# A change to a kernel

A Trainium2 kernel in Tile. Each change is traced through the code before it is run; then its result is given, and at the end why.

## The inputs

From the reference program:

~~~python
D_MODEL = 1024
BATCH = 1
SEQ = 2048
DEPTH = 2
GRID_W = 64
CHUNK = 128
Q_BLOCK = 128
D_A = D_MODEL // 2
H_A = 8
HD_A = D_A // H_A
D_B = D_MODEL // 2
HEAD_DIM = 64
H_B = D_B // HEAD_DIM
KV_HEADS = 2
Q_PER_KV = H_B // KV_HEADS
D_KV = KV_HEADS * HEAD_DIM
ROPE_AXIS_DIM = HEAD_DIM // 2
ROPE_THETA = 10000.0
EPS = 1e-6
SPLITS = (D_A, D_A, D_A, D_B, D_KV, D_KV, D_B)
D_IN = sum(SPLITS)
D_MIX = D_A + D_B
kernel_name = "hybrid_gmlp_axial_gqa_encoder"
_drawn_inputs = setup_inputs
def setup_inputs(seed: int = 0) -> dict:
    key = jax.random.key(seed)
    ks = jax.random.split(key, 12)
    f32 = jnp.float32
    x = jax.random.normal(ks[0], (BATCH, SEQ, D_MODEL), f32)
    w_in = jax.random.normal(ks[1], (DEPTH, D_MODEL, D_IN), f32) * D_MODEL ** -0.5
    w_out = jax.random.normal(ks[2], (DEPTH, D_MIX, D_MODEL), f32) * D_MIX ** -0.5
    pre_g = 1.0 + 0.05 * jax.random.normal(ks[3], (DEPTH, D_MODEL), f32)
    post_g = 1.0 + 0.05 * jax.random.normal(ks[4], (DEPTH, D_MODEL), f32)
    ln_a_g = 1.0 + 0.05 * jax.random.normal(ks[5], (DEPTH, D_A), f32)
    ln_a_b = 0.02 * jax.random.normal(ks[6], (DEPTH, D_A), f32)
    spatial_w = jax.random.normal(ks[7], (DEPTH, H_A, CHUNK, CHUNK), f32) * CHUNK ** -0.5
    spatial_b = 1.0 + 0.05 * jax.random.normal(ks[8], (DEPTH, H_A, CHUNK), f32)
    q_norm_g = 1.0 + 0.05 * jax.random.normal(ks[9], (DEPTH, HEAD_DIM), f32)
    k_norm_g = 1.0 + 0.05 * jax.random.normal(ks[10], (DEPTH, HEAD_DIM), f32)
    return {"x": x, "w_in": w_in, "w_out": w_out, "pre_g": pre_g, "post_g": post_g,
            "ln_a_g": ln_a_g, "ln_a_b": ln_a_b, "spatial_w": spatial_w, "spatial_b": spatial_b,
            "q_norm_g": q_norm_g, "k_norm_g": k_norm_g}
def setup_inputs(seed=0):
    import zlib
    import numpy as np
    out = dict(_drawn_inputs(seed))
    spreads = {}
    factors = {'ln_a_b': 3.579, 'q_norm_g': 8.0, 'k_norm_g': 8.0}
    for name, (base, spread) in spreads.items():
        noise = np.random.default_rng([zlib.crc32(name.encode()), seed]).standard_normal(out[name].shape)
        drawn = base * np.exp(spread * noise) if base else spread * noise
        out[name] = __import__('jax').numpy.asarray(drawn.astype(out[name].dtype))
    for name, factor in factors.items():
        out[name] = (out[name] * factor).astype(out[name].dtype)
    return out
~~~

## The kernel

This version passes the check below. Parts that the changes do not touch are left out, as marked.

~~~python
from contextlib import ExitStack
import concourse.bass as bass
import concourse.tile as tile
from concourse import bass_utils, mybir
from concourse.bass import ds, ts
from concourse.masks import make_identity
from concourse._compat import with_exitstack
F32 = mybir.dt.float32
F32R = mybir.dt.float32r
F16 = mybir.dt.float16
I32 = mybir.dt.int32
AF = mybir.ActivationFunctionType
ALU = mybir.AluOpType
AX = mybir.AxisListType
PSUM = bass.MemoryType.PSUM
DRAM = bass.MemoryType.DRAM
P = 128
D = 1024
ND = D // P
GRP = 512
TPG = GRP // P
NH = 8
HD = 64
NKV = 2
EPS = 1e-6
WB = 256
VW = 2 * HD + 2
VN = 2 * HD + 1
C_U, C_VA, C_GA, C_Q, C_K, C_GB = 0, 512, 1024, 1536, 2048, 2304
RSQRT_MAGIC = float(0x5F3759DF)
# ... lines 31 to 33 left out
NORM_SCALE = -8192.0 / D ** 0.5
W_SPREAD = 2.0 ** -28
# ... lines 36 to 38 left out
def encoder(ctx: ExitStack, tc, x, w_in, w_out, pre_g, post_g, ln_a_g, ln_a_b,
# ... lines 40 to 44 left out
    NG = S // GRP
    HN = 2
    NQ = NH // NKV
    const = ctx.enter_context(tc.tile_pool(name="const", bufs=1))
# ... lines 49 to 52 left out
    lay = ctx.enter_context(tc.tile_pool(name="lay", bufs=1))
    small = ctx.enter_context(tc.tile_pool(name="small", bufs=2))
    psum = ctx.enter_context(tc.tile_pool(name="psum", bufs=1, space=PSUM))
    dram = ctx.enter_context(tc.tile_pool(name="dram", bufs=1, space=DRAM))
    def big_t(shape, name, dt=F32R):
        return big.tile(shape, dt, name=name, tag="big")
    def w_t(shape, name, dt=F32R):
        return wp.tile(shape, dt, name=name, tag="w")
    def f_t(name, n=GRP, dt=F32):
        return fp.tile([P, n], dt, name=name, tag="f")
    def row_t(name, shape=(P, D), dt=F32):
        return rowp.tile(list(shape), dt, name=name, tag="row")
    def ps_t(name):
        return psum.tile([P, GRP], F32, name=name, tag="ps", bufs=8)
# ... lines 67 to 71 left out
            def f(*args, **kw):
                return tc.keep_in_program_order(call(*args, **kw))
            return f
    PE, ACT, DVE, POOL = Pinned(nc.tensor), Pinned(nc.scalar), Pinned(nc.vector), Pinned(nc.gpsimd)
    SP = Pinned(nc.sync)
    ident = const.tile([P, P], F32, name="ident")
    make_identity(nc, ident)
    ones = const.tile([P, P], F32, name="ones")
    nc.vector.memset(ones, 1.0)
    ones1 = ones[0:1]
    junk = const.tile([P, GRP], mybir.dt.bfloat16, name="junk")
# ... lines 83 to 85 left out
    gb_d = [dram.tile([P, TPG, NH * HD], F32, name=f"gb_d{g}") for g in range(NG)]
# ... lines 87 to 94 left out
    def rsqrt_steps(ms, n, tag, v):
        y = small.tile([P, n], F32, name="rs_y", tag=f"rs_y{tag}")
        t = small.tile([P, n], F32, name="rs_t", tag=f"rs_t{tag}")
        steps = [lambda: v.tensor_scalar(y.bitcast(I32), ms.bitcast(I32), -0.5, RSQRT_MAGIC, ALU.mult, ALU.add)]
        for _ in range(3):
            steps += [lambda: v.tensor_tensor(t, y, y, ALU.mult),
                      lambda: v.scalar_tensor_tensor(t, t, -0.5, ms, ALU.mult, ALU.mult),
                      lambda: v.scalar_tensor_tensor(y, t, 1.5, y, ALU.add, ALU.mult)]
        return y, steps
    def rsqrt_row_steps(ss, z, tag, v, eps=D * EPS):
        m = small.tile([P, 1], F32, name="rs_m", tag=f"rs_m{tag}")
        t = small.tile([P, 1], F32, name="rs_t", tag=f"rs_t{tag}")
        steps = [lambda: v.tensor_scalar(m, ss[:, 0:1], ss[:, 1:2], eps, ALU.add, ALU.add),
                 lambda: v.tensor_scalar(z.bitcast(I32), m.bitcast(I32), -0.5, RSQRT_MAGIC, ALU.mult, ALU.add)]
        for c in (-3.0, -12.0, -768.0):
            steps += [lambda: v.tensor_scalar(t, z, z, m, ALU.mult, ALU.mult),
                      lambda c=c: v.tensor_scalar(z, t, c, z, ALU.add, ALU.mult)]
        return steps
    def rsqrt_rows(parts, v, eps=D * EPS):
        z, steps = rsqrt_rows_steps(parts, v, eps)
# ... lines 115 to 123 stand in the diff
            steps += [lambda: v.tensor_tensor(t, z, z, ALU.mult),
                      lambda: v.tensor_tensor(t, t, m, ALU.mult),
                      lambda c=c: v.scalar_tensor_tensor(z, t, c, z, ALU.add, ALU.mult)]
        return z, steps
    def rsqrt(ms, n, tag):
        y, steps = rsqrt_steps(ms, n, tag, nc.vector)
        for f in steps:
            f()
        return y
    def top_scale(e, total, v, top):
# ... lines 134 to 136 left out
        v.tensor_scalar(ei, ei, float(97 << 23), top, ALU.max, ALU.min)
    class Obj:
        pass
    class Background:
        def __init__(self):
            self.now = 0
            self.jobs = []
            self.most = 4
        def add(self, delay, f):
            self.jobs.append((self.now + delay, f))
            self.jobs.sort(key=lambda j: j[0])
        def tick(self):
            self.now += 1
            for _ in range(self.most):
                if self.jobs and self.jobs[0][0] <= self.now:
                    self.jobs.pop(0)[1]()
        def flush(self):
            while self.jobs:
                self.jobs.pop(0)[1]()
    bg = Background()
    turned = {}
    PASSES = ((0, 0), (0, 1), (1, 0))
    class Project:
        def __init__(self, l):
            self.l = l
            self.g_col = None
            self.opening = l == 0
        def norm_col(self):
            self.g_col = lay.tile([P, ND], F32, name="g_col")
            nc.sync.dma_start(self.g_col, pre_g[self.l].rearrange("(d p) -> p d", p=P))
        def norm_row(self):
            self.g_col = lay.tile([P, ND], F32, name="g_col")
            self.g_row = f_t("fa")[0:ND, 0:P]
            SP.dma_start(self.g_row, pre_g[self.l].rearrange("(d p) -> d p", p=P))
        def norm_turn(self):
            ps = ps_t("pt")
            PE.transpose(ps[:, 0:ND], self.g_row, ident[0:ND, 0:ND])
# ... lines 174 to 179 stand in the diff
                def load(i, raw=raw, c=C_GB + n * WB, queue=SP):
# ... lines 181 to 187 stand in the diff
            raw = big_t([P, 2, ND, WB], "w_big", F32)
            for n in range(2):
                self.fill_w(raw[:, n], [C_GB + n * WB])
            return [self.split_steps(w, raw[:, n]) for n, w in enumerate(self.w_first)]
        def columns(self):
            self.cols = lay.tile([P, 8], F32, name="cols")
            self.two, self.c, self.e, self.eps = [self.cols[:, i:i + 1] for i in range(4)]
            self.two_e, self.two_c = self.cols[:, 4:6], self.cols[:, 6:8]
            self.ysq = lay.tile([P, NG, 4], F32, name="ysq")
        def gains(self):
            l = self.l
            self.gain_q = lay.tile([P, 2, HD], F32, name="gain_q")
            self.gain_k = lay.tile([P, 2, HD], F32, name="gain_k")
# ... lines 201 to 206 left out
        def gain_steps(self, v):
            top = small.tile([P, 2], F32, name="g_top")
            e = small.tile([P, 1], F32, name="g_exp")
            inv = small.tile([P, 1], F32, name="g_inv")
# ... lines 211 to 224 left out
        def spatial_weights(self):
# ... lines 226 to 231 left out
            sq = small.tile([P, 4], F32, name="ws_sq", bufs=1)
            for hf in range(2):
                raw = f_t("fa")
# ... lines 235 to 243 left out
            def scale():
                nc.vector.tensor_scalar(sq[:, 2:3], sq[:, 0:1], sq[:, 1:2], W_SPREAD, ALU.add, ALU.mult)
                ps = ps_t("pe")
                PE.matmul(ps[:, 0:1], ones, sq[:, 2:3], start=True, stop=True)
                top_scale(sq[:, 2:3], ps[:, 0:1], nc.vector, float(157 << 23))
                nc.vector.tensor_scalar(sq[:, 3:4].bitcast(I32), sq[:, 2:3].bitcast(I32), -1.0, float(254 << 23),
                                        ALU.mult, ALU.add)
                nc.vector.tensor_scalar(self.lng, self.lng, sq[:, 3:4], 1.0 / V_SCALE, ALU.mult, ALU.mult)
            def split(hf):
                sl = slice(hf * GRP, (hf + 1) * GRP)
# ... lines 254 to 259 left out
            lnb = f_t("fb")
            nc.sync.dma_start(lnb, ln_a_b[l].partition_broadcast(P))
            sb = f_t("fc").rearrange("p (c i) -> p c i", c=4)
# ... lines 263 to 265 left out
            def bias():
                ps = ps_t("pt").rearrange("p (c i) -> p c i", c=4)
                for c in range(4):
                    for h in range(2):
                        e = (2 * c + h) * HD
                        PE.matmul(ps[h * HD:(h + 1) * HD, c], lnb[:, e:e + HD], wsT[:, 2 * e:2 * e + P],
                                  start=True, stop=True)
                nc.vector.tensor_tensor(self.zbias, ps, sb, ALU.add)
            bg.add(WS_DELAY + 14, bias)
        def load_w(self, cols):
            raw = w_t([P, ND, WB], "w_raw", F32)
            self.fill_w(raw, cols)
            return raw
        def fill_w(self, raw, cols):
            n = WB // len(cols)
# ... lines 281 to 311 stand in the diff
                ei = w.e.bitcast(I32)
# ... lines 313 to 333 stand in the diff
                    high(d)
                    low(d)
                return f
            w.high, w.low = high, low
            def rest():
                dve.tensor_scalar(inv.bitcast(I32), w.e.bitcast(I32), -1.0, float(254 << 23), ALU.mult, ALU.add)
                dve.tensor_scalar(w.u, inv, 1.0 / NORM_SCALE, None, ALU.mult)
                dve.tensor_scalar(w.hu, inv, 0.5 / NORM_SCALE, None, ALU.mult)
                dve.tensor_scalar(w.hu2, inv, inv, 0.5 / NORM_SCALE ** 2, ALU.mult, ALU.mult)
                dve.tensor_scalar(w.eps, w.e, w.e, EPS * NORM_SCALE ** 2, ALU.mult, ALU.mult)
                w.ready = True
            return [part(0), part(1), square, scale] + [piece(d) for d in range(ND)] + [rest]
        def split_w(self, raw, delay, pinned):
            w = Obj()
            steps = self.split_steps(w, raw, *((ACT, DVE) if pinned else (nc.scalar, nc.vector)))
            for f in steps[:3]:
                f()
            bg.add(delay, steps[3])
            for n, f in enumerate(steps[4:]):
                bg.add(delay + 2 + n, f)
            return w
        def hT_jobs(self, g):
            hT = big_t([P, 2, ND, GRP], "hT", F16)
# ... lines 357 to 359 left out
            parts = small.tile([P, TPG, 2], F32, name="ss_x", bufs=2)
            def load(j, queue=SP if self.l == 0 and g < 2 else nc.sync):
                if done:
                    src = h_d[(g - 1) * TPG + j]
                    xs[j] = xt = [f_t("x_h") for _ in range(2)]
                    for i in range(2):
                        nc.sync.dma_start(xt[i], src[:, i * GRP:(i + 1) * GRP])
                    return
                row = row_t("x_t")
                xs[j] = [row[:, 0:GRP], row[:, GRP:D]]
                queue.dma_start(row, x_src(self.l, g * TPG + j))
            def squares(j):
                junk = ps_t("sq")
                for i in range(2):
                    act.activation(junk, xs[j][i], AF.Square, accum_out=parts[:, j, i:i + 1])
            def scale(j, z):
                ACT.activation(xs[j][0], xs[j][0], AF.Copy, scale=z)
                POOL.tensor_scalar(xs[j][1], xs[j][1], z, None, ALU.mult)
            def chain(j):
                z = small.tile([P, 1], F32, name="rs_x", bufs=4)
                for f in rsqrt_row_steps(parts[:, j], z, "x", DVE):
                    f()
                return z
            def one(j):
                scale(j, chain(j))
            def chain_two(j):
                return rsqrt_rows(parts[:, j:j + 2], DVE)
            def two(j):
                z = chain_two(j)
                for n in range(2):
                    scale(j + n, z[:, n:n + 1])
            def turn(j, q):
                ps = ps_t("pt").rearrange("p (d t) -> p d t", d=4)
                for d in range(4):
                    PE.transpose(ps[:, d, :], xs[j][q][:, d * P:(d + 1) * P], ident)
                return ps
            turned[id(hT)] = set()
            def high(j, q, ps):
                ds4, sl = slice(4 * q, 4 * q + 4), slice(j * P, (j + 1) * P)
                act.copy(hT[:, 0, ds4, sl], ps)
            def low(j, q, ps):
                ds4, sl = slice(4 * q, 4 * q + 4), slice(j * P, (j + 1) * P)
                dve.tensor_tensor(hT[:, 1, ds4, sl], ps, hT[:, 0, ds4, sl], ALU.subtract)
                turned[id(hT)].add((j, q))
            def trans(j, q):
                def f():
                    ps = turn(j, q)
                    high(j, q, ps)
# ... lines 408 to 413 stand in the diff
        def proj_tok(self, hT, j, w, ps=None, c0=0):
            assert id(hT) not in turned or {(j, 0), (j, 1)} <= turned[id(hT)]
            if ps is None:
                ps = ps_t("pp")
            n = 0
            for a, b in (sorted(PASSES, key=lambda p: p[1]) if self.opening else PASSES):
                for d in range(ND):
                    PE.matmul(ps[:, c0:c0 + WB], hT[:, a, d, j * P:(j + 1) * P], w.hl[:, b, d, :],
                              start=(n == 0), stop=(n == 3 * ND - 1))
                    n += 1
                bg.tick()
            self.opening = False
            return ps
        def proj_ch(self, hT, w, c0):
            ps = ps_t("pp")
            n = 0
            for a, b in PASSES:
                for d in range(ND):
                    PE.matmul(ps, w.hl[:, b, d, c0:c0 + P], hT[:, a, d, :],
                              start=(n == 0), stop=(n == 3 * ND - 1))
                    n += 1
                    if n % 4 == 0:
                        bg.tick()
            return ps
        def rope_rows(self, g, gain):
# ... lines 439 to 441 left out
            nc.gpsimd.tensor_tensor(cs, cs, gain.unsqueeze(1).broadcast_to([P, TPG, 2, HD]), ALU.mult)
            return cs
        def norm_rope(self, banks, n, tb, eps):
            ms = small.tile([P, len(banks), 2, n], F32, name="ms_q", tag=f"ms_q{n}")
            for i, src in enumerate(banks):
                sq = f_t("fb").rearrange("p (t h d) -> p t h d", t=2, d=HD)[:, :, 0:n]
                nc.scalar.activation(sq, src, AF.Square)
                nc.vector.tensor_reduce(ms[:, i], sq, AX.X, ALU.add)
            msf = ms.rearrange("p b t h -> p (b t h)")
            nc.vector.tensor_scalar(msf, msf, 1.0 / HD, eps, ALU.mult, ALU.add)
            rs = rsqrt(msf, len(banks) * 2 * n, f"q{n}").rearrange("p (b t h) -> p b t h", t=2, h=n)
            outs = []
            for i, src in enumerate(banks):
                qn, t1, t2 = [f_t("fc").rearrange("p (t h d) -> p t h d", t=2, d=HD)[:, :, 0:n] for _ in range(3)]
                for t in range(2):
                    for h in range(n):
                        nc.scalar.activation(qn[:, t, h], src[:, t, h], AF.Copy, scale=rs[:, i, t, h:h + 1])
                tbi = tb[:, 2 * i:2 * i + 2]
                nc.vector.tensor_tensor(t1, qn, tbi[:, :, 0:1, :].broadcast_to([P, 2, n, HD]), ALU.mult)
                for c in range(0, HD, 32):
                    for lo, hi in ((c, c + 16), (c + 16, c)):
                        nc.vector.tensor_tensor(t2[:, :, :, lo:lo + 16], qn[:, :, :, hi:hi + 16],
                                                tbi[:, :, 1:2, lo:lo + 16].broadcast_to([P, 2, n, 16]), ALU.mult)
# ... lines 465 to 470 stand in the diff
                ps = self.proj_tok(hT, 2 * i, w)
                banks.append(self.proj_tok(hT, 2 * i + 1, w, ps, WB))
            return banks
        def do_kv(self, g, banks, w, tb):
            k_st, k_lo, v32, _ = self.kv
            b4 = [ps.rearrange("p (t h d) -> p t h d", t=2, d=HD) for ps in banks]
            for i, ps in enumerate(b4):
                t = g * TPG + 2 * i
                nc.scalar.activation(v32[:, t:t + 2], ps[:, :, 2:4], AF.Copy, scale=w.u)
            krs = self.norm_rope([ps[:, :, 0:2] for ps in b4], NKV, tb, w.eps)
            for i, kr in enumerate(krs):
                kk = f_t("kk").rearrange("p (n a d) -> p n a d", a=2, d=HD)
                for j in range(2):
                    nc.scalar.copy(kk[:, NKV * j:NKV * (j + 1)], kr[:, j].unsqueeze(2).broadcast_to([P, NKV, 2, HD]))
                    def trans(t=g * TPG + 2 * i + j, j=j, kk=kk):
                        pk = ps_t("pt")
                        for k in range(NKV):
                            PE.transpose(pk[:, k * P:(k + 1) * P], kk[:, NKV * j + k], ident)
                        pk = pk[:, 0:NKV * P].rearrange("p (k s) -> p k s", k=NKV)
                        tt = slice(t * P, (t + 1) * P)
                        nc.scalar.copy(k_st[:, :, tt], pk)
                        nc.vector.tensor_tensor(k_lo[0:HD, :, tt], pk[0:HD], k_st[0:HD, :, tt], ALU.subtract)
                    bg.add(KK_DELAY + 2 * (2 * i + j), trans)
        def do_q(self, g, banks, b, w, tb):
            qrs = self.norm_rope([ps.rearrange("p (t h d) -> p t h d", t=2, d=HD) for ps in banks], 4,
                                 tb, w.eps)
            for i, qr in enumerate(qrs):
                def trans(i=i, qr=qr):
# ... lines 499 to 504 left out
                    lo = f_t("fl", dt=F16)
                    nc.scalar.copy(hi, ps)
                    nc.vector.tensor_tensor(lo, ps, hi, ALU.subtract)
                    for a, part in enumerate((hi, lo)):
                        for h in range(2):
                            dst = q_d[g][b, a, 2 * i:2 * i + 2, :, h * 2 * P:(h + 1) * 2 * P]
# ... lines 511 to 519 left out
        def do_va(self, g, vs):
# ... lines 521 to 524 left out
            for j, vh in enumerate(vs):
# ... lines 526 to 532 left out
                def mix(s=s, j=j):
                    zt = f_t("fb").rearrange("p (c i) -> p c i", c=4)
                    pz = ps_t("pt").rearrange("p (c i) -> p c i", c=4)
                    parts = (s.hi, s.lo)
# ... lines 537 to 549 left out
        def do_gate(self, g, c, pg, pu, w):
# ... lines 551 to 553 left out
            th = f_t("fa")
# ... lines 555 to 563 left out
        def do_gb(self, g, banks, b, w):
            for i, ps in enumerate(banks):
                th = f_t("fa")
# ... lines 567 to 570 left out
        def scale_v(self):
            v32, v16 = self.kv[2:]
            top = small.tile([P, 1], F32, name="v_top")
            row = small.tile([1, 1], F32, name="v_row")
            e = small.tile([P, 1], F32, name="v_exp")
            def spread():
                nc.vector.tensor_reduce(top, v32.rearrange("p t k d -> p (t k d)"), AX.X, ALU.max,
                                        apply_absolute_value=True)
            def turn():
                ps = ps_t("pt")
                PE.transpose(ps[0:1, 0:P], top[:, 0:1], ident)
                nc.vector.tensor_reduce(row, ps[0:1, 0:P], AX.X, ALU.max)
# ... lines 583 to 585 left out
            def scale():
                nc.vector.tensor_copy(e, self.top[:, 0:1])
                ei = e.bitcast(I32)
                nc.vector.tensor_scalar(ei, ei, EXP_BITS, None, ALU.bitwise_and)
                nc.vector.tensor_scalar(ei, ei, float(97 << 23), None, ALU.max)
                nc.vector.tensor_scalar(ei, ei, -1.0, V_TOP, ALU.mult, ALU.add)
                nc.vector.tensor_scalar(self.two, e, 2.0, None, ALU.mult)
                self.scaled = True
            self.scaled = False
            def apply(i):
                def f():
                    t = slice(4 * i, 4 * i + 4)
                    hi = v16[:, t, :, HD:2 * HD]
                    nc.scalar.activation(hi, v32[:, t], AF.Copy, scale=e)
                    nc.vector.scalar_tensor_tensor(v16[:, t, :, 0:HD], v32[:, t], e, hi, ALU.mult, ALU.subtract)
                    nc.vector.memset(v16[:, t, :, 2 * HD:VW], 1.0)
# ... lines 602 to 608 left out
        def out_scale(self):
            sq = small.tile([P, ND], F32, name="wo_sq", bufs=1)
            for c in range(ND):
                o = Obj()
                def load(o=o, c=c):
                    o.row = row_t("wo_row")
                    nc.sync.dma_start(o.row, w_out[self.l, c * P:(c + 1) * P, :])
# ... lines 616 to 619 left out
            def add():
                nc.vector.tensor_reduce(self.e, sq, AX.X, ALU.add)
                nc.vector.tensor_scalar(self.e, self.e, W_SPREAD, None, ALU.mult)
            def scale():
                ps = ps_t("pe")
                PE.matmul(ps[:, 0:1], ones, self.e, start=True, stop=True)
                top_scale(self.e, ps[:, 0:1], nc.vector, float(157 << 23))
                self.scaled_out = True
# ... lines 628 to 630 left out
        def run(self, kv, first, last_jobs, first_wo):
# ... lines 632 to 635 left out
            def start(g):
# ... lines 637 to 642 left out
                for j in range(TPG):
                    if early:
                        bg.add((0, 1, 2, 5)[j], lambda j=j: jobs.load(j))
                    else:
                        jobs.load(j)
                if jobs.done:
                    for m in range(len(trans)):
# ... lines 650 to 652 left out
                for j in range(TPG):
                    bg.add(k + (5, 6, 8, 9)[j], lambda j=j: jobs.squares(j))
                for j in range(0, TPG, 2):
                    bg.add(k + 7 + 3 * j // 2, lambda j=j: jobs.two(j))
                for m in range(len(trans)):
# ... lines 658 to 660 left out
            cols = {"kv": [C_K], "va0": [C_VA], "va1": [C_VA + WB]}
            for b in range(2):
                cols[f"gb{b}"] = [C_GB + b * WB]
                cols[f"q{b}"] = [C_Q + b * WB]
            for c in range(4):
                cols[f"g{c}"] = [C_GA + c * P, C_U + c * P]
            w, raws = {"gb0": self.w_first[0], "gb1": self.w_first[1]}, {}
            def load(name):
                raws[name] = self.load_w(cols[name])
# ... lines 670 to 675 stand in the diff
                    pu = self.proj_ch(hTs[g], w[name], P)
                    self.do_gate(g, int(name[1]), pg, pu, w[name])
                    return
                if name == "va":
                    vs = []
                    for j in range(TPG):
                        ps = self.proj_tok(hTs[g], j, w["va0"])
                        self.proj_tok(hTs[g], j, w["va1"], ps, WB)
                        v = f_t("fv")
                        for b in range(2):
                            sl = slice(b * WB, (b + 1) * WB)
                            nc.scalar.activation(v[:, sl], ps[:, sl], AF.Copy, scale=w[f"va{b}"].u)
                        vs.append(v)
# ... lines 689 to 693 left out
                banks = self.banked(hTs[g], w[name])
                if name == "kv":
                    self.do_kv(g, banks, w[name], tb)
                elif name[0] == "q":
                    self.do_q(g, banks, int(name[1]), w[name], tb)
                else:
                    self.do_gb(g, banks, int(name[2]), w[name])
            order, todo = [], {}
            def before(*fs):
                todo.setdefault(len(order), []).extend(fs)
            def shift(name, nxt):
                before(lambda: split(name, W_DELAY))
                if nxt:
                    before(lambda: load(nxt))
            def calm():
                bg.most = 2
# ... lines 710 to 715 stand in the diff
            def finish_trans(g):
                while left[g]:
                    left[g].pop(0)()
            for g in gs:
                if g > 0:
                    shift(*(("kv", "q0"), ("q0", "va0"), ("va0", "va1"))[g - 1])
                    before(lambda g=g: finish_trans(g))
                if g == 1:
                    before(calm)
                if g + 1 < NG:
                    before(lambda g=g: start(g + 1))
                if g == 0:
                    if self.l == 0:
                        before(lambda: bg.add(8, lambda: (load("kv"), self.gains())))
                        before(lambda: bg.add(20, lambda: self.scale_gains(DVE)))
                    else:
                        before(lambda: load("kv"))
                order += [("gb0", g), ("gb1", g)]
# ... lines 734 to 782 left out
    def attend(l, kv, nxt):
        k_st, k_lo, _, v16 = kv
        wo = []
        pj = layers[l]
        g_post = None
        def wout_steps():
            assert pj.scaled_out
            wo.extend(big_t([P, 2, ND // 2, D], "wo", F16) for _ in range(2))
            def step(c, hf):
                def f():
                    if hf == 0:
                        step.raw = row_t("wo_raw")
                        nc.sync.dma_start(step.raw, w_out[l, c * P:(c + 1) * P, :])
                    raw = step.raw[:, hf * GRP:(hf + 1) * GRP]
                    hi, lo = [wo[c // 4][:, a, c % 4, hf * GRP:(hf + 1) * GRP] for a in range(2)]
                    ACT.activation(raw, raw, AF.Copy, scale=pj.e)
                    ACT.copy(hi, raw)
                    POOL.tensor_tensor(lo, raw, hi, ALU.subtract)
# ... lines 801 to 837 left out
        def max_row(u, dve):
            s = state[u]
            s.m = small.tile([P, NQ], F32, name="m_neg", bufs=3)
            dve.tensor_reduce(s.m, s.mx, AX.X, ALU.max, negate=True)
        def stack_max(u, pe, act, dve):
            s = state[u]
            t, kv = units[u]
            ps = ps_t("t2")
            pe.transpose(ps[0:NQ, 0:P], s.m, ident)
            for i in range(2):
                rows = small.tile([NQ, P], F16, name="m_rows", bufs=4)
                if i == 0:
                    hi = rows
                    act.activation(rows, ps[0:NQ, 0:P], AF.Copy, bias=EXP_SHIFT)
                else:
                    dve.scalar_tensor_tensor(rows, ps[0:NQ, 0:P], EXP_SHIFT, hi, ALU.add, ALU.subtract)
                nc.sync.dma_start(m_d[t][kv, i].rearrange("(h p) -> h p", p=P), rows)
        def finish(u):
            t, kv = units[u]
            s, tl = state[u], tiles[t]
            r = slice(kv * NQ * HD, (kv + 1) * NQ * HD)
            def heads(ap):
                return ap[:, r].rearrange("p (k h e) -> p h k e", k=2, h=2)
            def gate():
                if kv == 0:
                    tl.on = f_t("o_tok")
# ... lines 864 to 869 stand in the diff
            def mul():
                av = s.av[:, :, 0:HD].rearrange("p (h k) e -> p h k e", h=2)
                DVE.tensor_tensor(heads(tl.on), av, heads(tl.gb), ALU.mult)
            return gate, mul
        def turn_steps(t, cs):
            tl = tiles[t]
            def trans():
                tl.py = ps_t("py")
                for n, c in enumerate(cs):
                    PE.transpose(tl.py[:, n * P:(n + 1) * P], tl.on[:, c * P:(c + 1) * P], ident)
            def split():
                src = tl.py[:, 0:len(cs) * P].rearrange("p (c t) -> p c t", t=P)
                hi, lo = [tl.y[:, 4 + cs[0]:5 + cs[-1], a] for a in range(2)]
                ACT.copy(hi, src)
                DVE.tensor_tensor(lo, src, hi, ALU.subtract)
            return trans, split
        post_queue = []
        y_cols = small.tile([P, 8], F32, name="y_cols", bufs=1)
        def bounds():
            inv, tb = y_cols[:, 2:4], y_cols[:, 4:6]
            v = nc.vector
            v.tensor_scalar(inv.bitcast(I32), pj.two_e.bitcast(I32), -1.0, float(254 << 23), ALU.mult, ALU.add)
# ... lines 892 to 911 left out
        def load_y(s, t, raw=True):
# ... lines 913 to 923 left out
                def f():
                    if first and n == 0:
                        s.ps[hf] = ps_t("pout")
                    PE.matmul(s.ps[hf], s.y[:, c, a, :], wo[c // 4][:, b, c % 4, hf * GRP:(hf + 1) * GRP],
                              start=first and n == 0, stop=last and n == len(mms) - 1)
# ... lines 929 to 932 left out
        parts = [Obj() for _ in held]
# ... lines 934 to 938 left out
                    def f():
                        if hf == 0:
                            s.o = row_t("o_t")
                        ACT.copy(s.o[:, halves[hf]], s.ps[hf])
                        if hf == 1:
                            nc.sync.dma_start(a_d[j], s.o)
# ... lines 945 to 957 left out
                def f():
                    ACT.activation(junk, s.ps[hf], AF.Square, accum_out=s.ss[:, hf:hf + 1])
                    DVE.tensor_tensor(s.o[:, halves[hf]], s.ps[hf], g_post[:, halves[hf]], ALU.mult)
                    if hf == 1:
                        post_queue.extend(post_steps(s, t))
# ... lines 963 to 984 left out
        def gain_part(s, hf, engine):
            def gain(i):
                sl = slice(hf * GRP + i * WB, hf * GRP + (i + 1) * WB)
# ... lines 988 to 999 left out
        def last_steps():
            t = NT - 1
            s = tiles[t]
            trans, split = turn_steps(t, (2, 3))
# ... lines 1004 to 1009 left out
        def post_steps(s, t):
            def add(hf, z):
                DVE.scalar_tensor_tensor(s.o[:, halves[hf]], s.o[:, halves[hf]], z, s.x[:, halves[hf]],
                                         ALU.mult, ALU.add)
                if t == NT - 1:
                    nc.sync.dma_start(x_dst(l, t)[:, halves[hf]], s.o[:, halves[hf]])
# ... lines 1016 to 1019 left out
            chain = rsqrt_row_steps(s.ss, z, "o", DVE, pj.eps)
            steps = chain + [heavy(lambda: add(0, z)), heavy(lambda: add(1, z)), store]
            if nxt is not None and t < HN * TPG:
                ss = small.tile([P, 2], F32, name="ss_o", bufs=4)
                zh = small.tile([P, 1], F32, name="rs_o", bufs=4)
                def square(hf):
                    return lambda: ACT.activation(s.x[:, halves[hf]], s.o[:, halves[hf]], AF.Square,
                                                  accum_out=ss[:, hf:hf + 1])
                def scale(hf):
                    return heavy(lambda: DVE.tensor_scalar(s.x[:, halves[hf]], s.o[:, halves[hf]], zh, None, ALU.mult))
                def trans(q):
                    def f():
                        ps = ps_t("pt").rearrange("p (d t) -> p d t", d=4)
                        for d in range(4):
                            PE.transpose(ps[:, d, :], s.x[:, (4 * q + d) * P:(4 * q + d + 1) * P], ident)
                        ds4, sl = slice(4 * q, 4 * q + 4), slice(t * P, (t + 1) * P)
                        ACT.copy(nxt.first[:, 0, ds4, sl], ps)
                        DVE.tensor_tensor(nxt.first[:, 1, ds4, sl], ps, nxt.first[:, 0, ds4, sl], ALU.subtract)
# ... lines 1038 to 1048 left out
        steps = NQ * NG
# ... lines 1050 to 1119 left out
            tiles[t].gb = f_t("gb")
# ... lines 1121 to 1137 left out
        if nxt is not None:
            def first_rows():
                nxt.first = big_t([P, 2, ND, GRP], "hT", F16)
            def first_weights():
                steps, second = nxt.early_steps()
# ... lines 1143 to 1161 left out
        def turn_at(k, t, cs):
            trans, split = turn_steps(t, cs)
# ... lines 1164 to 1166 left out
            def f():
                nonlocal fill_to
                fill.extend(steps())
                fill_to = to
# ... lines 1171 to 1235 left out
        trans, split, mms, after, posts = last_steps()
# ... lines 1237 to 1241 left out
        if nxt is None:
# ... lines 1243 to 1248 left out
            for hf in range(2):
                if hf:
                    run(after[1])
                DVE.tensor_tensor(out_g[:, halves[hf]], s.o[:, halves[hf]], g_post[:, halves[hf]], ALU.mult)
# ... lines 1253 to 1256 left out
        for n, f in enumerate(gb_pieces):
            bg.add(1 + n, f)
        bg.add(2, trans)
        bg.add(2, split)
        bg.add(5, lambda: run(mms[0] + after[0] + gain_part(s, 0, POOL)))
        bg.add(8, lambda: run(mms[1] + after[1] + gain_part(s, 1, POOL)))
        bg.add(11, lambda: run(posts[:4]))
        bg.add(12, lambda: run(posts[4:8]))
        for n, f in enumerate(posts[8:]):
# ... lines 1266 to 1316 stand in the diff
        v_t = big_t([P, 2, NT * NKV * HD], "v_st")
        kv.append(v_t.bitcast(F32)[:, 0].rearrange("p (t k d) -> p t k d", t=NT, k=NKV))
        v_h = v_t.bitcast(F16).rearrange("p a n -> p (a n)")[:, 4 * NT * NKV * HD - NT * NKV * VW:]
        kv.append(v_h.rearrange("p (t k d) -> p t k d", t=NT, k=NKV))
        att = attend(l, kv, layers[l + 1] if l + 1 < DEPTH else None)
        layers[l].run(kv, layers[l].first, *next(att))
        for _ in att:
            pass
_INS = ['x', 'w_in', 'w_out', 'pre_g', 'post_g', 'ln_a_g', 'ln_a_b', 'spatial_w', 'spatial_b',
        'q_norm_g', 'k_norm_g']
def _rope_table(seq):
    import numpy as np
    pos = np.arange(seq)
    inv = (np.float32(10000.0) ** (-np.arange(0, 32, 2, dtype=np.float32) / np.float32(32))).astype(np.float32)
    parts = []
    for p in (pos // 64, pos % 64):
        ang = p.astype(np.float32)[:, None] * inv[None, :]
        parts.append((np.cos(ang), np.sin(ang)))
    c = np.concatenate([parts[0][0], parts[0][0], parts[1][0], parts[1][0]], axis=1)
    s = np.concatenate([-parts[0][1], parts[0][1], -parts[1][1], parts[1][1]], axis=1)
    return np.ascontiguousarray(np.concatenate([c, s], axis=1).astype(np.float32))
def kernel(**inputs):
# ... lines 1339 to 1348 left out
    for name, a in given:
        arrays[f"in_{name}_dram"] = a
        args.append(nc.dram_tensor(f"in_{name}_dram", a.shape, _mybir.dt.from_np(a.dtype), kind="ExternalInput").ap())
    args.append(nc.dram_tensor("out_0_dram", shape, _mybir.dt.float32, kind="ExternalOutput").ap())
# ... lines 1353 to 1356 left out
~~~

## The check

Each version is built for the chip and then run in the instruction-level simulator with its race detector on. The run must end, and the outputs must be finite and agree with the reference within bounds. A version can fail by a data race, a semaphore race, a deadlock, NaN or inf, wrong values, a read of memory that it has not written, or a refusal by the build. The simulator fills memory that was never written with NaN and refuses most reads of bytes that still belong to an earlier tile. Tile gives a tile its slot at its first write; tiles of one tag take their slots in the order in which the code first writes them, while other ready work may be reordered; a deadlock over slots is found when the kernel is built.

## Change 1, to the kernel above

~~~diff
--- before.py
+++ after.py
@@ -115,9 +115,9 @@
         for f in steps:
             f()
         return z
-    def rsqrt_rows_steps(parts, v, eps):
+    def rsqrt_rows_steps(parts, v, eps, tag=""):
         n = parts.shape[1]
-        m, z, t = [small.tile([P, n], F32, name=f"rr_{i}", bufs=2) for i in range(3)]
+        m, z, t = [small.tile([P, n], F32, name=f"rr{tag}_{i}", bufs=2) for i in range(3)]
         steps = [lambda: v.scalar_tensor_tensor(m, parts[:, :, 0], eps, parts[:, :, 1], ALU.add, ALU.add),
                  lambda: v.tensor_scalar(z.bitcast(I32), m.bitcast(I32), -0.5, RSQRT_MAGIC, ALU.mult, ALU.add)]
         for c in (-3.0, -12.0, -768.0):
@@ -174,6 +174,7 @@
             DVE.tensor_copy(self.g_col, ps[:, 0:ND])
         def begin(self):
             self.w_first = [Obj(), Obj()]
+            self.w_raw = []
             steps = []
             for n, w in enumerate(self.w_first):
                 raw = w_t([P, ND, WB], "w_raw", F32)
@@ -181,7 +182,8 @@
                     ds4 = slice(4 * i, 4 * i + 4)
                     queue.dma_start(raw[:, ds4], w_in[self.l, 4 * i * P:(4 * i + 4) * P, c:c + WB]
                                       .rearrange("(d p) e -> p d e", p=P))
-                steps.append(([load], self.split_steps(w, raw, sums=4)))
+                self.w_raw.append(raw)
+                steps.append(([load], self.split_steps(w, raw, plain=True)))
             return steps
         def early_steps(self):
             self.w_first = [Obj(), Obj()]
@@ -281,31 +283,19 @@
             for i, c in enumerate(cols):
                 nc.sync.dma_start(raw[:, :, i * n:(i + 1) * n],
                                   w_in[self.l, :, c:c + n].rearrange("(d p) e -> p d e", p=P))
-        def split_steps(self, w, raw, act=ACT, dve=DVE, sums=0):
+        def split_steps(self, w, raw, act=ACT, dve=DVE, plain=False):
             w.ready = False
             col = small.tile([P, 32], F32, name="w_col", bufs=5)
             top, w.eg, sq, inv = col[:, 0:ND], col[:, ND:2 * ND], col[:, 16:17], col[:, 17:18]
             w.e, w.u, w.hu, w.hu2, w.eps = [col[:, 24 + i:25 + i] for i in range(5)]
             def part(i):
                 sl = slice(i * ND // 2, (i + 1) * ND // 2)
-                if i == 0 and sums:
-                    def f():
-                        for d in range(sums):
-                            junk = f_t("fb")
-                            act.activation(junk[:, 0:WB], raw[:, d], AF.Square, scale=self.g_col[:, d:d + 1],
-                                           accum_out=col[:, 18 + d:19 + d])
-                    return f
                 return lambda: dve.tensor_reduce(top[:, sl], raw[:, sl], AX.X, ALU.max, apply_absolute_value=True)
             def square():
-                ds8 = slice(sums, ND)
-                dve.tensor_tensor(top[:, ds8], top[:, ds8], self.g_col[:, ds8], ALU.mult)
-                dve.tensor_reduce(sq, top[:, ds8], AX.X, ALU.max, apply_absolute_value=True)
-                if sums:
-                    dve.tensor_reduce(inv, col[:, 18:18 + sums], AX.X, ALU.add)
-                    dve.tensor_scalar(sq, sq, sq, inv, ALU.mult, ALU.add)
-                    dve.tensor_scalar(sq, sq, W_SPREAD, None, ALU.mult)
-                else:
-                    dve.tensor_scalar(sq, sq, sq, W_SPREAD, ALU.mult, ALU.mult)
+                if not plain:
+                    dve.tensor_tensor(top, top, self.g_col, ALU.mult)
+                dve.tensor_reduce(sq, top, AX.X, ALU.max, apply_absolute_value=True)
+                dve.tensor_scalar(sq, sq, sq, W_SPREAD, ALU.mult, ALU.mult)
             def scale():
                 ps = ps_t("pe")
                 PE.matmul(ps[:, 0:1], ones, sq, start=True, stop=True)
@@ -313,21 +303,24 @@
                 dve.tensor_scalar(ei, ps[:, 0:1].bitcast(I32), -0.5, RSQRT_MAGIC, ALU.mult, ALU.add)
                 dve.tensor_scalar(ei, ei, EXP_BITS, None, ALU.bitwise_and)
                 dve.tensor_scalar(ei, ei, float(87 << 23), float(187 << 23), ALU.max, ALU.min)
-                dve.tensor_scalar(w.eg, self.g_col, w.e, None, ALU.mult)
+                if not plain:
+                    dve.tensor_scalar(w.eg, self.g_col, w.e, None, ALU.mult)
+            def factor(d):
+                return w.e if plain else w.eg[:, d:d + 1]
             def high(d, on_dve=False):
                 if d == 0:
                     w.hl = w_t([P, 2, ND, WB], "w_hl", F16)
                 if on_dve:
-                    dve.tensor_scalar(w.hl[:, 0, d], raw[:, d], w.eg[:, d:d + 1], None, ALU.mult)
+                    dve.tensor_scalar(w.hl[:, 0, d], raw[:, d], factor(d), None, ALU.mult)
                     return
-                act.activation(w.hl[:, 0, d], raw[:, d], AF.Copy, scale=w.eg[:, d:d + 1])
+                act.activation(w.hl[:, 0, d], raw[:, d], AF.Copy, scale=factor(d))
             def low(d, lo=None):
                 if lo:
                     scaled = f_t("fb")[:, 0:WB]
-                    lo.tensor_scalar(scaled, raw[:, d], w.eg[:, d:d + 1], None, ALU.mult)
+                    lo.tensor_scalar(scaled, raw[:, d], factor(d), None, ALU.mult)
                     lo.tensor_tensor(w.hl[:, 1, d], scaled, w.hl[:, 0, d], ALU.subtract)
                     return
-                dve.scalar_tensor_tensor(w.hl[:, 1, d], raw[:, d], w.eg[:, d:d + 1], w.hl[:, 0, d],
+                dve.scalar_tensor_tensor(w.hl[:, 1, d], raw[:, d], factor(d), w.hl[:, 0, d],
                                                  ALU.mult, ALU.subtract)
             def piece(d):
                 def f():
@@ -408,6 +401,7 @@
                     low(j, q, ps)
                 return f
             jobs = Obj()
+            jobs.parts = parts
             jobs.load, jobs.squares, jobs.one, jobs.two, jobs.turn, jobs.done = load, squares, one, two, turn, done
             jobs.high, jobs.low, jobs.scale, jobs.chain, jobs.chain_two = high, low, scale, chain, chain_two
             return hT, [trans(j, q) for j in range(TPG) for q in range(2)], jobs
@@ -465,6 +459,68 @@
                 nc.vector.tensor_tensor(qn, t1, t2, ALU.add)
                 outs.append(qn)
             return outs
+        def open_rows(self, jobs):
+            self.h32 = big_t([P, ND, GRP], "h32", F32)
+            self.z4 = lay.tile([P, TPG], F32, name="z4")
+            self.z_half = lay.tile([P, TPG], F32, name="z_half")
+            self.ze = lay.tile([P, TPG, 2], F32, name="ze")
+            self.jobs0 = jobs
+        def open_turn(self, j):
+            for q in range(2):
+                ps = self.jobs0.turn(j, q)
+                dst = self.h32[:, 4 * q:4 * q + 4, j * P:(j + 1) * P]
+                if j == 0 and q == 1:
+                    DVE.tensor_copy(dst, ps)
+                else:
+                    ACT.copy(dst, ps)
+        def open_weight(self, n, d):
+            raw = self.w_raw[n]
+            DVE.tensor_scalar(raw[:, d], raw[:, d], self.g_col[:, d:d + 1], None, ALU.mult)
+        def open_norm(self):
+            z, steps = rsqrt_rows_steps(self.jobs0.parts, DVE, D * EPS, "4")
+            for f in steps:
+                f()
+            DVE.tensor_copy(self.z4, z)
+            DVE.tensor_scalar(self.z_half, z, 0.5 / NORM_SCALE, None, ALU.mult)
+        def open_spread(self):
+            ps = ps_t("pz")
+            for j in range(TPG):
+                diag = f_t("fb")[:, 0:P]
+                DVE.tensor_scalar(diag, ident, self.z4[:, j:j + 1], None, ALU.mult)
+                PE.matmul(ps[:, j * P:(j + 1) * P], ones, diag, start=True, stop=True)
+            self.z_row = f_t("z_row")
+            ACT.copy(self.z_row, ps)
+        def open_split(self, d):
+            h, hT = self.h32[:, d], self.first
+            POOL.tensor_tensor(h, h, self.z_row, ALU.mult)
+            ACT.copy(hT[:, 0, d], h)
+            POOL.tensor_tensor(hT[:, 1, d], h, hT[:, 0, d], ALU.subtract)
+            if d == ND - 1:
+                turned[id(hT)] = {(j, q) for j in range(TPG) for q in range(2)}
+        def open_block(self, n):
+            banks = []
+            for j in range(TPG):
+                if j % 2 == 0:
+                    banks.append(ps_t("pp"))
+                ps = banks[-1][:, (j % 2) * WB:(j % 2 + 1) * WB]
+                for d in range(ND):
+                    PE.matmul(ps, self.h32[:, d, j * P:(j + 1) * P], self.w_raw[n][:, d, :],
+                              start=d == 0, stop=d == ND - 1)
+                    if d == 3 and n == 0 and j + 1 < TPG:
+                        self.open_turn(j + 1)
+                        self.jobs0.squares(j + 1)
+                    if d in (2, 5, 7):
+                        bg.tick()
+                if j % 2:
+                    bg.add(max(1, 10 - bg.now), lambda i=j // 2: self.open_gate(n, i, banks[i]))
+        def open_gate(self, n, i, ps):
+            th = f_t("fa")
+            for t in range(2):
+                sl = slice(t * WB, (t + 1) * WB)
+                ACT.activation(th[:, sl], ps[:, sl], AF.Tanh, scale=self.z_half[:, 2 * i + t:2 * i + t + 1])
+            DVE.scalar_tensor_tensor(th, th, 1.0, ps, ALU.add, ALU.mult)
+            nc.sync.dma_start(gb_d[0][:, 2 * i:2 * i + 2, n * WB:(n + 1) * WB],
+                              th.rearrange("p (t e) -> p t e", t=2))
         def banked(self, hT, w):
             banks = []
             for i in range(TPG // 2):
@@ -670,6 +726,10 @@
             def split(name, delay):
                 w[name] = self.split_w(raws.pop(name), delay, name in ("kv", "q0"))
             def block(name, g):
+                if self.l == 0 and g == 0 and name in ("gb0", "gb1"):
+                    self.open_block(int(name[2]))
+                    self.opening = False
+                    return
                 assert all(w[n].ready for n in (("va0", "va1") if name == "va" else (name,)))
                 if name[0] == "g" and name[1] != "b":
                     pg = self.proj_ch(hTs[g], w[name], 0)
@@ -710,6 +770,8 @@
             def keep_e():
                 for b in range(2):
                     nc.vector.tensor_copy(self.two_e[:, b:b + 1], w[f"gb{b}"].e)
+                    if self.l == 0:
+                        nc.vector.tensor_scalar(self.ze[:, :, b], self.z4, w[f"gb{b}"].e, None, ALU.mult)
             def spread_two():
                 assert self.scaled
                 nc.vector.tensor_scalar(self.two_e, self.two_e, self.two, None, ALU.mult)
@@ -864,6 +926,8 @@
                 s.rd = small.tile([P, NQ], F32, name="rden")
                 DVE.tensor_scalar(s.rd, s.av[:, :, HD], pj.two_c[:, kv:kv + 1], None, ALU.mult)
                 DVE.reciprocal(s.rd, s.rd)
+                if l == 0 and t < TPG:
+                    DVE.tensor_scalar(s.rd, s.rd, pj.ze[:, t, kv:kv + 1], None, ALU.mult)
                 gv = heads(tl.gb)
                 rd = s.rd.rearrange("p (h k) -> p h k", h=2).unsqueeze(3)
                 DVE.tensor_tensor(gv, gv, rd.broadcast_to([P, 2, 2, HD]), ALU.mult)
@@ -1266,51 +1330,33 @@
             bg.add(13 + n, f)
     layers = [Project(l) for l in range(DEPTH)]
     pj = layers[0]
-    pj.first, trans, jobs = pj.hT_jobs(0)
+    pj.first, _, jobs = pj.hT_jobs(0)
+    pj.open_rows(jobs)
     jobs.load(0)
     pj.norm_row()
     (loads, steps), (loads2, steps2) = pj.begin()
     loads[0](0)
     loads[0](1)
+    for j in range(1, TPG):
+        jobs.load(j)
     loads2[0](0)
     loads2[0](1)
     pj.norm_turn()
+    pj.open_turn(0)
     jobs.squares(0)
-    for j in range(1, TPG):
-        jobs.load(j, ACT)
-    steps[0]()
-    z = jobs.chain(0)
-    steps[1]()
-    jobs.scale(0, z)
-    steps[2]()
-    banks = [jobs.turn(0, 0)]
-    jobs.squares(1)
-    steps[3]()
-    banks.append(jobs.turn(0, 1))
-    jobs.high(0, 0, banks[0])
-    w = pj.w_first[0]
     for d in range(ND):
-        w.high(d, d % 2 == 1)
-        if d == 2:
-            jobs.high(0, 1, banks[1])
-    for q in range(2):
-        jobs.low(0, q, banks[q])
-    z = jobs.chain(1)
-    for d in (ND - 2, ND - 1):
-        w.low(d, POOL)
-    jobs.squares(2)
-    jobs.scale(1, z)
-    jobs.squares(3)
-    for d in range(ND - 2):
-        w.low(d)
-    steps[12]()
-    z2 = jobs.chain_two(2)
-    for m, f in enumerate(trans[2:]):
-        bg.add((2, 2, 4, 4, 7, 7)[m], f)
-    for j in range(2):
-        bg.add(2, lambda j=j: jobs.scale(2 + j, z2[:, j:j + 1]))
+        pj.open_weight(0, d)
+    for n in range(4):
+        for d in range(2):
+            bg.add(5 + n, lambda d=2 * n + d: pj.open_weight(1, d))
+    bg.add(9, pj.open_norm)
+    for n, f in enumerate(steps):
+        bg.add((4, 5, 9, 10, 11, 12, 13, 14, 15, 16, 17, 18, 18)[n], f)
     for n, f in enumerate(steps2):
-        bg.add((5, 5, 8, 9, 10, 10, 10, 10, 11, 11, 11, 11, 11)[n], f)
+        bg.add((13, 14, 15, 17, 19, 20, 21, 22, 23, 24, 25, 26, 26)[n], f)
+    bg.add(28, pj.open_spread)
+    for d in range(ND):
+        bg.add(31 + 2 * d, lambda d=d: pj.open_split(d))
     for l in range(DEPTH):
         k_t = big_t([P, 2, NKV, S], "k_t", F16)
         kv = [k_t[:, 0], k_t[:, 1]]
~~~

### Trace

1. Hunks in order.
 - `rsqrt_rows_steps` gains `tag`, giving small tiles `rr4_0..2`.
 - `begin` keeps `self.w_raw` and builds `split_steps(..., plain=True)`.
 - `split_steps` drops `sums`. With `plain` it skips the `g_col` products and uses `w.e` through `factor`.
 - `jobs.parts` is exposed.
 - New `open_*` methods use `h32` (tag big, 8*512*4 = 16 KiB), `z4`, `z_half`, `ze`, PSUM `pz` and `pp`, and f tiles `z_row`, `fb`, `fa`.
 - `block` reroutes gb0 and gb1 of layer 0, group 0.
 - `keep_e` writes `ze`, and the attention gate multiplies `rd` by `ze`.
 - The opening schedule is rewritten.

2. Who writes `g_col` and the weights before their first read? `pj.norm_turn()` copies `g_col` on DVE. Then `for d in range(ND): pj.open_weight(0, d)` scales all eight pieces of raw 0, and only after that does the first block run. For raw 1, `bg.add(5 + n, ...)` covers d=0,1 at tick 5 through d=6,7 at tick 8. Block 0 ticks at d in (2,5,7), which is 3 per j and 12 in all, so block 1 starts at tick 12. Could a backlog push a scaling past 12? Jobs due by tick 8 are 8 weights, 2 parts, 1 gains job and at most 18 from `start(1)`, 29 in all, against 4*8 = 32. Even if some slipped, ticks 9 to 12 add 16 places and due order keeps the weights ahead. Raw 1 is scaled in time.

3. Does the split of the weights see scaled data exactly once? Both step lists have 4+8+1 = 13 entries, and both tuples have 13 numbers. `part(0)` of w0 is due at 4, after the direct scaling; `part(0)` of w1 is due at 13, after 8. `plain` skips `top*g_col`, and `factor(d)` returns `w.e`, so the product is raw*g*e, as with `eg` before. `w.eg` is unwritten when plain, and its only printed readers were `high` and `low`, which now call `factor`. The range rule is the one the non-`sums` branch already used: every piece by its maximum.

4. `h32`, by trips. `open_turn(0)` runs before any block and fills tokens 0..127 for both q. In block 0 at j=0, d=3, `open_turn(1)` fills tokens 128..255, and the j=1 matmuls follow. At j=2 `open_turn(3)` fills the last ones; j=3 is stopped by `j + 1 < TPG`. Block 1 turns nothing, and all columns exist. Row q holds features (4q+d)*128+p, matching raw `"(d p) e -> p d e"`. `xs` is never scaled in place for group 0, so h32 is plain x.

5. Matmul legality and PSUM bits. lhsT is F32 [128,128] and rhs is F32 [128,256], with output half a bank. Per the Trainium skill's PSUM page, a first matmul clears bits of the whole 2 KiB bank, not data. Group j even has ended (d == ND-1) before group j odd starts, so its sums stay. The interleaved transposes write other tiles. `open_spread` runs four single-matmul groups one after another: also sound.

6. Are eight PSUM slots enough, or does PE wait on a gate issued later? Bank 0 of block 0 is held from tick 0 to its gate at `max(1, 10 - 6)` = 4 ticks on, due 10. Bank 1 starts at tick 6 and ends at 12, gate due 13. Between them come two `pt` and one `sq` per trip, each read by a copy or activation issued right behind it. With slots taken from a free pool, held banks number two, perhaps three with block 1, plus transients. That stays below 8.

7. Is the norm ready for the gates? `squares(3)` is issued at j=2, d=3, after tick 7. `open_norm` is due at 9, and the earliest gate at 10; jobs are sorted by due time, so the norm is traced first even with a backlog. `parts` is [P,4,2], so n=4; the arguments `(parts, DVE, D * EPS, "4")` match `(parts, v, eps, tag)`. z copies into `z4` [P,4].

8. Does the gate arithmetic agree? The usual path has ps = e*z*(x·gw), and `hu` = 0.5/(e*NORM_SCALE). Here ps = x·gw and `z_half` = z*0.5/NORM_SCALE, so the tanh argument is equal. The stored value is (1+tanh)*ps, lacking z*e. In `gate`, after the reciprocal, `rd` is multiplied by `pj.ze[:, t, kv]` = z4[t]*e of gb kv. The columns of unit kv are kv*256..., which is block b=kv; t<4 with l==0 is exactly group 0. The body of `do_gb` is left out, but `keep_e` carrying e into `two_e` fits this form. The DMA writes `gb_d[0][:, 2i:2i+2, n*256:...]` from [P,2,256], and shapes agree.

9. When is `keep_e` traced? Its call is left out. z4 exists from tick 9, and w.e of gb1 comes at `scale`, due 17. A call within the first block would fail, but it looks up both `gb` weights and feeds attention scaling; the printed lines do not fix its place.

10. Ready asserts. gb0 of group 1 starts at tick 24 with `rest` due 18. Jobs due by 18 are at most 47, against 72 places. Then `calm` sets most=2. `rest` of gb1 is due 26, and gb1 of group 1 begins at tick 36, with 24 places meanwhile; the jobs still left that are due by 26 are four, and they run first. `opening` is False, which only restores normal pass order.

11. The delayed hT of group 0. `open_spread` is due 28, `open_split` 31 to 45. ones.T @ diag gives z of each token on all partitions, matching h32's free axis. h32 is overwritten only after block 1 ended at tick 24. POOL touches SBUF only: `h`, `z_row`, hT. `turned` is set at d=7, and hT of group 0 is next read after the remaining gb blocks, near tick 96. Added jobs are one per two ticks. `two` of group 2 is due well before tick 48, and due order protects it from later jobs, so `finish_trans` meets scaled rows.

12. Slots. Big: h32, hT1, hT0, hT2 are first written before h32 ends near 45; k_t and v_t come near 96, when h32 is free. The peak does not exceed hT0..3 plus k_t and v_t. Tag w: raw0, raw1, kv raw, hl0, hl1 make five by tick 19; raw0 is released about 18 and raw1 about 26, before later weights pile up. Rows: SP loads for group 1 may wait for rows 1..3 of group 0, but their turns and squares need only loads already ahead on SP, so no cycle. `z_row` holds one f slot for some twenty ticks of short-lived f tiles. The bufs counts are left out. New lay and small bytes are a few hundred at most.

13. Operands. [P,1] scalars are fp32. ACT reads PSUM with a `z_half` pointer. `th` and `ps` in `scalar_tensor_tensor` use a single PSUM input. `ze[:, :, b]` is a strided fp32 write, and `z4` is dense. All are legal.

14. Weighing. No printed line yields a fault. The riskiest new access is the read of `ze` in `gate`, which pairs with the unscaled store of `open_gate`; it is closed by the `self.l == 0` write in `keep_e` and the `t < TPG` test. Residual risk lies in the hidden place of `keep_e`, slot counts and the tick backlog. The forecast is a pass.

Verdict before the run: it passes the check (chance of passing: 80 in 100).

### Result

The version passed the check. It also gave the right result on a Trainium2 chip.

## Why change 1 passed

A near version read memory that it had not written, or went out of bounds:

~~~text
RuntimeError: Attempt to read data for sbuf tensor z_half_147 (id: 13) accessed memory that's uninitialized
~~~

From that version to this one:

~~~diff
--- before.py
+++ after.py
@@ -513,11 +513,13 @@
                         bg.tick()
                 if j % 2:
-                    th = f_t("fa")
-                    for t in range(2):
-                        sl = slice(t * WB, (t + 1) * WB)
-                        ACT.activation(th[:, sl], banks[-1][:, sl], AF.Tanh, scale=self.z_half[:, j - 1 + t:j + t])
-                    DVE.scalar_tensor_tensor(th, th, 1.0, banks[-1], ALU.add, ALU.mult)
-                    nc.sync.dma_start(gb_d[0][:, j - 1:j + 1, n * WB:(n + 1) * WB],
-                                      th.rearrange("p (t e) -> p t e", t=2))
+                    bg.add(max(1, 10 - bg.now), lambda i=j // 2: self.open_gate(n, i, banks[i]))
+        def open_gate(self, n, i, ps):
+            th = f_t("fa")
+            for t in range(2):
+                sl = slice(t * WB, (t + 1) * WB)
+                ACT.activation(th[:, sl], ps[:, sl], AF.Tanh, scale=self.z_half[:, 2 * i + t:2 * i + t + 1])
+            DVE.scalar_tensor_tensor(th, th, 1.0, ps, ALU.add, ALU.mult)
+            nc.sync.dma_start(gb_d[0][:, 2 * i:2 * i + 2, n * WB:(n + 1) * WB],
+                              th.rearrange("p (t e) -> p t e", t=2))
         def banked(self, hT, w):
             banks = []
@@ -1348,5 +1350,5 @@
         for d in range(2):
             bg.add(5 + n, lambda d=2 * n + d: pj.open_weight(1, d))
-    bg.add(7, pj.open_norm)
+    bg.add(9, pj.open_norm)
     for n, f in enumerate(steps):
         bg.add((4, 5, 9, 10, 11, 12, 13, 14, 15, 16, 17, 18, 18)[n], f)
~~~

The weak point is that a job on the `bg` list must write `z_half` before the gate reads it. `open_block` ticks at `if d in (2, 5, 7)`, so the first bank is complete after six ticks.

The near version gated inline there, while `bg.add(7, pj.open_norm)` had not been traced. The activation with `scale=self.z_half[...]` therefore came first in program order, and the message names exactly that tensor: `z_half_147`, "uninitialized".

Now `bg.add(max(1, 10 - bg.now), ...)` puts that gate at 6 + 4 = 10, and the second bank's gate at 12 + 1 = 13. The norm is due at 9. `self.jobs.sort(key=lambda j: j[0])` keeps the norm ahead even under a backlog.

The move from 7 to 9 closes a second gap. Tick 7 falls at j = 2, d = 2, one piece before `self.jobs0.squares(j + 1)` writes the last row of `parts` at d = 3. A norm run at that tick would have read that row unwritten (not run separately). Tick 9 is at d = 7, after it.

The rule comes from the code's tick order and from the message.

The trace in hindsight. The forecast was right. Step 7 decided it: norm due at 9, first gate at 10, `squares(3)` after tick 7, order kept by due time. Step 6's ticks 10 and 13 recount correctly.

Step 6 is false in "each read by a copy or activation issued right behind it": the `sq` tile is only the output of the `AF.Square` activation, and nothing reads it.

Step 14 calls `ze` the riskiest access; the near version broke at `z_half`.

Step 9 rested on the left-out call of `keep_e`. Steps 2 and 10 rested on job counts from partly unprinted `start`, and steps 11 and 12 on left-out schedules and slot counts. The pass settles those doubts for this version.

To carry over. When a computation moves onto a tick-driven job list, count the ticks at which each reader is traced and at which the job and its own inputs are traced; check both the job before its reader and the inputs before the job.
